# A change to a kernel

A Trainium2 kernel in raw Bass. Each change is traced through the code before it is run; then its result is given, and at the end why.

## The inputs

From the reference program:

~~~python
D_MODEL = 1024
BATCH = 1
SEQ = 256
DEPTH = 2
CTX_LEN = 256
GRID_W = 64
ROPE_BASE = 10000.0
NORM_EPS = 1e-6
LN_EPS = 1e-5
NEG_INF = -1e30
N_MOD = 9
FFN_RES = 0.5
D_FF = 2816
A_HEADS = 8
A_KV_HEADS = 2
A_HEAD_DIM = 64
A_WINDOW = 128
A_BLOCK = 128
B_CH = 512
B_KERNEL = 31
A_Q_W = A_HEADS * A_HEAD_DIM
A_KV_W = A_KV_HEADS * A_HEAD_DIM
AB_IN_W = A_Q_W + 2 * A_KV_W + 2 * B_CH
AB_OUT_W = A_Q_W + B_CH
C_HEADS = 8
C_Q_LORA = 256
C_KV_LORA = 256
C_NOPE = 128
C_ROPE = 64
C_V = 128
C_BLOCK = 128
kernel_name = "hybrid_prefix_dit_macaron_block"
_drawn_inputs = setup_inputs
def setup_inputs(seed: int = 0) -> dict:
    key = jax.random.key(seed)
    ks = jax.random.split(key, 32)
    f32 = jnp.float32
    n_even = (DEPTH + 1) // 2
    n_odd = DEPTH // 2
    def w(k, shape, fan_in, gain=1.0):
        return jax.random.normal(k, shape, f32) * (gain * fan_in ** -0.5)
    def ones_noise(k, shape):
        return 1.0 + 0.02 * jax.random.normal(k, shape, f32)
    def small(k, shape):
        return 0.02 * jax.random.normal(k, shape, f32)
    return {
        "x": jax.random.normal(ks[0], (BATCH, SEQ, D_MODEL), f32),
        "c": jax.random.normal(ks[1], (BATCH, D_MODEL), f32),
        "ctx": jax.random.normal(ks[2], (BATCH, CTX_LEN, D_MODEL), f32),
        "c_ctx": jax.random.normal(ks[3], (D_MODEL,), f32),
        "w_mod": w(ks[4], (DEPTH, D_MODEL, N_MOD * D_MODEL), D_MODEL, 0.5),
        "b_mod": small(ks[5], (DEPTH, N_MOD * D_MODEL)),
        "g_norm": ones_noise(ks[6], (DEPTH, 3, D_MODEL)),
        "ffn_w_in": w(ks[7], (DEPTH, 2, D_MODEL, 2 * D_FF), D_MODEL),
        "ffn_w_out": w(ks[8], (DEPTH, 2, D_FF, D_MODEL), D_FF),
        "ab_w_in": w(ks[9], (n_even, D_MODEL, AB_IN_W), D_MODEL),
        "a_sink": 0.5 * jax.random.normal(ks[10], (n_even, A_HEADS), f32),
        "b_w_dw": w(ks[11], (n_even, B_KERNEL, B_CH), B_KERNEL),
        "b_b_dw": small(ks[12], (n_even, B_CH)),
        "b_ln_g": ones_noise(ks[13], (n_even, B_CH)),
        "b_ln_b": small(ks[14], (n_even, B_CH)),
        "ab_w_out": w(ks[15], (n_even, AB_OUT_W, D_MODEL), AB_OUT_W),
        "c_w_dq": w(ks[16], (n_odd, D_MODEL, C_Q_LORA), D_MODEL),
        "c_g_q": ones_noise(ks[17], (n_odd, C_Q_LORA)),
        "c_w_uq": w(ks[18], (n_odd, C_Q_LORA, C_HEADS * (C_NOPE + C_ROPE)), C_Q_LORA),
        "c_w_dkv": w(ks[19], (n_odd, D_MODEL, C_KV_LORA + C_ROPE), D_MODEL),
        "c_g_kv": ones_noise(ks[20], (n_odd, C_KV_LORA)),
        "c_w_uk": w(ks[21], (n_odd, C_KV_LORA, C_HEADS * C_NOPE), C_KV_LORA),
        "c_w_uv": w(ks[22], (n_odd, C_KV_LORA, C_HEADS * C_V), C_KV_LORA),
        "c_w_o": w(ks[23], (n_odd, C_HEADS * C_V, D_MODEL), C_HEADS * C_V),
        "g_final": ones_noise(ks[24], (D_MODEL,)),
    }
def setup_inputs(seed=0):
    import zlib
    import numpy as np
    out = dict(_drawn_inputs(seed))
    spreads = {}
    factors = {'b_mod': 2.697,
     'g_norm': 8.0,
     'a_sink': 8.0,
     'b_b_dw': 28.725,
     'b_ln_g': 37.213,
     'b_ln_b': 41.964,
     'c_g_q': 8.0,
     'c_g_kv': 22.354,
     'g_final': 23.341}
    for name, (base, spread) in spreads.items():
        noise = np.random.default_rng([zlib.crc32(name.encode()), seed]).standard_normal(out[name].shape)
        drawn = base * np.exp(spread * noise) if base else spread * noise
        out[name] = __import__('jax').numpy.asarray(drawn.astype(out[name].dtype))
    for name, factor in factors.items():
        out[name] = (out[name] * factor).astype(out[name].dtype)
    return out
~~~

## The kernel

This version passes the check below. Parts that the changes do not touch are left out, as marked.

~~~python
from contextlib import ExitStack
import numpy as np
import concourse.bass as bass
from concourse import mybir
P = 128
D = 1024
DT = D // P
LAT, CTX = 256, 256
TOK = LAT + CTX
D_FF = 2816
GROUPS = (8, 8, 6)
SLAB = 2048
HALF = SLAB // 2
HEADS = 8
A_DIM, A_KV, B_CH, TAPS = 64, 2, 512, 31
CT = B_CH // P
PAD = TAPS // 2
NOPE, ROPE, C_V, LORA = 128, 64, 128, 256
N_MOD = 9
MODT = N_MOD * DT
GRID_W = 64
NORM_EPS, LN_EPS = 1e-6, 1e-5
NEG = -1e30
FFN_SLABS = sum(g + 4 for g in GROUPS)
W_FFN0 = 0
W_AB = W_FFN0 + FFN_SLABS
W_FFN1 = W_AB + 7 + 4
W_FFN2 = W_FFN1 + FFN_SLABS
W_MLA = W_FFN2 + FFN_SLABS
W_FFN3 = W_MLA + 6 + 4
N_SLABS = W_FFN3 + FFN_SLABS
FFN_W = (W_FFN0, W_FFN1, W_FFN2, W_FFN3)
FFN_STEPS = sum(GROUPS)
FFN_OUTS = 4 * len(GROUPS)
B_FFN = (0, FFN_OUTS + 4, 2 * FFN_OUTS + 4, 3 * FFN_OUTS + 8)
# ... lines 36 to 41 stand in the diff
NORM_BASE = {}
_n = 0
for _name in NORMS:
    NORM_BASE[_name] = _n
    _n += NORM_TILES.get(_name, DT)
RES = {"ffn0": 0, "ab": 1, "ffn1": 2, "ffn2": 3, "mla": 4, "ffn3": 5, "final": 6}
V_G, V_BMOD, V_GF = 0, 48, 48 + 2 * MODT
V_BDW = V_GF + DT
V_LNG = V_BDW + CT
V_LNB = V_LNG + CT
V_GQ = V_LNB + CT
V_GKV = V_GQ + 2
V_SINK = V_GKV + 2
V_WDW = V_SINK + HEADS
N_VEC = V_WDW + CT * TAPS
C_ID, C_MASK, C_COS, C_SIN = 0, P, 3 * P, 3 * P + LAT
N_CONST = C_SIN + LAT
def build(nc, tokens, cond, cond_cols, vecs, consts, wmod, wstream, out):
# ... lines 60 to 62 left out
    with ExitStack() as ctx:
# ... lines 64 to 89 left out
        modc = sb("modc", [P, 2, 2 * MODT])
# ... lines 91 to 94 left out
        gate = sb("gate", [P, 6, 2, DT])
# ... lines 96 to 140 left out
        mod_cols = sem("mod_cols")
# ... lines 142 to 162 left out
        glu_done = sem("glu_done")
        conv_op = sem("conv_op")
        tap_first = sem("tap_first")
# ... lines 166 to 177 left out
        pt_hi = sem("pt_hi")
        pt_lo = sem("pt_lo")
        pv_done = sem("pv_done")
        rdiag_ready = sem("rdiag_ready")
        v_copy = sem("v_copy")
        ot_hi = sem("ot_hi")
        ot_lo = sem("ot_lo")
        ln_sum = sem("ln_sum")
        ln_mean = sem("ln_mean")
        ln_cent = sem("ln_cent")
        stat_sq = sem("stat_sq")
        stat_add = sem("stat_add")
        stat_ready = sem("stat_ready")
# ... lines 191 to 201 stand in the diff
            return hi[:, i, a:b], lo[:, i, a:b]
        AB_PIECES = []
        for t in range(4):
            AB_PIECES.append((ps[t % 2 + 2 * (t // 2 % 2)], *cols(h_hi, h_lo, t), ((0, LAT),),
                              (slab_done, W_AB + 5 + t // 2)))
        AB_PIECES.append((ps[0], *cols(h_hi, h_lo, 4), ((0, LAT),), (step_done, 1)))
        AB_PIECES.append((ps[2], *cols(h_hi, h_lo, 5), (), (step_done, 2)))
        MLA_STEPS = [[("kr", 0)], [("q", 0), ("q", 1)], [("q", 2), ("q", 3)], [("q", 4), ("q", 5)]]
        MLA_STEPS += [[("kn", 2 * i), ("kn", 2 * i + 1)] for i in range(4)]
        MLA_STEPS += [[("v", 2 * i), ("v", 2 * i + 1)] for i in range(4)]
        MLA_SIGNAL, n_step = [], 2
        for i in range(len(MLA_STEPS)):
            ends = {1: W_MLA + 3, 3: W_MLA + 4, 7: W_MLA + 5, 11: W_MLA + 6}.get(i)
            if ends is None:
# ... lines 216 to 241 left out
        def units(order):
            found, at = [], 0
            for h, qts in order:
                found.append((h, qts, at))
                at += len(qts)
# ... lines 247 to 270 left out
        def _(sp):
            def slab(w, slot, wait=None):
                if wait is not None:
                    sp.wait_ge(lo_ready, wait)
                sp.dma_start(raw[:, slot], wstream[ds(w, 1)].rearrange("a p n -> p (a n)")) \
                  .then_inc(raw_loaded[slot], 16)
            def mod_tile(n, slot, wait=None):
                if wait is not None:
                    sp.wait_ge(mod_dots, wait)
                sp.dma_start(mring[:, slot], wmod[ds(n, 1)].rearrange("a p n -> p (a n)")) \
                  .then_inc(mod_loaded[slot], 16)
            sp.dma_start(ccol[:], cond_cols).then_inc(in_cond, 16)
            for n in range(4):
                mod_tile(n, n)
            sp.dma_start(xT[:], tokens).then_inc(in_tok, 16)
            sp.dma_start(cst[:], consts).then_inc(in_small, 16)
            sp.dma_start(vec[:], vecs).then_inc(in_small, 16)
            for n in range(4, MOD_FIRST):
                mod_tile(n, n % 4, n - 3)
                if n == MOD_FIRST - 5:
                    slab(0, 0)
            slab(1, 1)
            sp.dma_start(cb[:], cond.partition_broadcast(P)).then_inc(in_rows, 16)
            for w in range(2, 4):
# ... lines 295 to 300 stand in the diff
                        for k in range(2):
                            n = i * 4 + (n0 + 2 * j + k)
# ... lines 303 to 314 stand in the diff
                        if last_ffn:
                            sp.wait_ge(both_split, w + (j - 1 - W_FFN3))
                            slab(w + j, (w0 + j) % 2)
                        else:
                            slab(w + j, (w0 + j) % 2, w + (j - 1))
            assert (w1 - W_FFN3) % 2 == 0
            only(w1, W_FFN3 + 2)
            only(W_FFN3 + 2, N_SLABS, True)
            for k in range(DT):
                sp.wait_ge(y_ready, k + 1)
                sp.dma_start(out[:, k], spare[:, k * LAT:(k + 1) * LAT]).then_inc(stored, 16)
            sp.wait_ge(stored, 16 * DT)
        @block.gpsimd
        def _(pool):
            pool.memset(ones[:], 1.0).then_inc(gp_const, 1)
            pool.memset(ypad[:], 0.0).then_inc(gp_const, 1)
            def split_lo(w, slot, width=SLAB):
                pool.wait_ge(hi_ready, w + 1)
                pool.tensor_tensor(w_lo[:, slot, 0:width], raw[:, slot, 0:width],
                                   w_hi[:, slot, 0:width].bitcast(F32), ALU.subtract).then_inc(lo_ready, 1)
# ... lines 335 to 342 stand in the diff
                    pool.tensor_tensor(conv[:, c], conv[:, c], tap_slot(n), ALU.add).then_inc(tap_add, 1)
            def loop(first, end):
                with pool.Fori(first, end - 1, 2) as w:
                    for j in range(2):
                        split_lo(w + j, (first + j) % 2)
            loop(0, W_AB + 2)
            for c in range(7):
                split_lo(W_AB + 2 + c, (W_AB + c) % 2)
                add_taps(ADDS_AFTER[c], ADDS_AFTER[c + 1])
            add_taps(ADDS_AFTER[7], CONV_ADDS)
            loop(W_AB + 9, W_FFN3)
            with pool.Fori(W_FFN3, N_SLABS - 1, 2) as w:
# ... lines 355 to 360 left out
        def _(act):
            def split_hi(w, slot, base, i=None):
                value = 16 * (base // 2 + 1)
                act.wait_ge(raw_loaded[slot], value if i is None else i * 16 + value)
                act.activation(w_hi[:, slot], raw[:, slot], ACT.Copy).then_inc(hi_ready, 1)
            def squares(n, sl, t, nt, i=None):
                k = sl if i is None else i + sl
                act.wait_ge(ss_sum[t], k + (5 * n + 1 if t else 4 * n))
                m = 2 * sl + t if i is None else i * 2 + (2 * sl + t)
                src = xT[:, m, 0:nt] if i is None else xT[:, ds(m, 1), 0:nt].rearrange("p a n -> p (a n)")
# ... lines 371 to 388 left out
            def ffn(s, name, nt, next_norm, after_norm=None):
                modulated(name, (0, 2, 3, 5)[s], nt)
                if after_norm is not None:
                    after_norm()
                w, f, b = FFN_W[s], s * FFN_STEPS, B_FFN[s]
                for g, size in enumerate(GROUPS):
                    with act.Fori(0, size - 1, 2) as i:
                        for j in range(2):
                            act.wait_ge(slab_done, i + (w + j + 1))
                            act.wait_ge(raw_loaded[(w + j) % 2], i * 8 + 16 * ((w + j + 2) // 2 + 1))
                            act.activation(w_hi[:, (w + j) % 2], raw[:, (w + j) % 2],
                                           ACT.Copy).then_inc(hi_ready, 1)
                            act.activation(sil[:, (f + j) % 2, 0:nt], ps[2 * ((f + j) % 2)][:, 0:nt],
                                           ACT.Silu).then_inc(sil_ready, 1)
                            act.wait_ge(pair_free, i + (f + j + 3))
                            act.activation(h_hi[:, ds(i + j, 1), 0:nt].rearrange("p a n -> p (a n)"),
                                           prod[:, (f + j) % 2, 0:nt], ACT.Copy).then_inc(hhi_ready, 1)
                    w, f = w + size, f + size
                    last = g == len(GROUPS) - 1
                    def out_step(j, i=None, split=True):
                        k = (lambda x: x) if i is None else (lambda x: i + x)
                        if last:
                            act.wait_ge(out_free[0], k(b + j + 3))
                            squares(RES[next_norm], j, 0, nt, i)
                        if split:
                            act.wait_ge(slab_done, k(w + j + 1))
                            value = 16 * ((w + j + 2) // 2 + 1)
                            act.wait_ge(raw_loaded[(w + j) % 2], value if i is None else i * 8 + value)
                            act.activation(w_hi[:, (w + j) % 2], raw[:, (w + j) % 2],
                                           ACT.Copy).then_inc(hi_ready, 1)
                        if last:
                            act.wait_ge(out_free[1], k(b + j + 3))
                            squares(RES[next_norm], j, 1, nt, i)
                    if w + 4 == N_SLABS:
                        for j in range(4):
                            out_step(j, split=j < 2)
                    else:
                        with act.Fori(0, 3, 2) as i:
                            for j in range(2):
                                out_step(j, i)
                    w, b = w + 4, b + 4
# ... lines 430 to 442 left out
            def attention(units, u0, sink, factor, pt_hi_buf, out_to, beside=None):
                for i in range(len(units) + 5):
                    if i < len(units):
                        h, qts, at = units[i]
# ... lines 447 to 450 left out
                        for n, (_, _, c0, width) in enumerate(spans(qts)):
                            last = act.activation(probs[:, i % 3, c0:c0 + width], ps[S_BANK[i % 3]][:, c0:c0 + width],
                                                  ACT.Exp, bias=nmax[:, at + n:at + n + 1], scale=factor,
                                                  accum_out=den[:, at + n:at + n + 1])
                        last.then_inc(exp_done, 1)
                        if sink:
                            act.activation(esink[:, at:at + len(qts)], nmax[:, at:at + len(qts)], ACT.Exp,
                                           bias=vec[:, V_SINK + h:V_SINK + h + 1]).then_inc(sink_done, 1)
                    if beside is not None and i < len(units):
# ... lines 460 to 473 left out
            def mixer_out(w, b, nt, next_norm):
                for j in range(4):
                    for t in range(2):
                        act.wait_ge(out_free[t], b + j + 3)
                        squares(RES[next_norm], j, t, nt)
# ... lines 479 to 492 left out
            ffn(0, "ffn0", TOK, "ab", lambda: (
                act.wait_ge(in_rows, 16),
                act.activation(cb[:], cb[:], ACT.Silu).then_inc(cond_ready, 1)))
            modulated("ab", 1, TOK)
            def tap_products(first, last):
                for n in range(first, last):
                    c, tap = add_tap(n)
                    if n >= 3:
                        act.wait_ge(tap_add, n - 2)
                    act.activation(tap_slot(n).rearrange("p (v n) -> p v n", v=2), ypad[:, c, :, tap:tap + LAT],
                                   ACT.Copy, scale=vec[:, V_WDW + c * TAPS + tap:V_WDW + c * TAPS + tap + 1]) \
                       .then_inc(tap_prod, 1)
            w = W_AB
            for c in range(CT):
                act.wait_ge(slab_done, w + c + 1)
                split_hi(w + c + 2, (w + c) % 2, w + c + 2)
# ... lines 509 to 515 stand in the diff
                                   bias=vec[:, V_BDW + c:V_BDW + c + 1],
                                   scale=vec[:, V_WDW + c * TAPS:V_WDW + c * TAPS + 1]).then_inc(tap_first, 1)
                tap_products(ADDS_AFTER[c], ADDS_AFTER[c + 1])
            for j in range(N_AB):
                if j in (0, 2, 4):
                    x = w + 4 + j // 2
                    act.wait_ge(slab_done, x + 1)
                    split_hi(x + 2, x % 2, x + 2)
                if j == N_AB - 1:
                    act.wait_ge(slab_done, w + 7)
                    act.wait_ge(piece_lo, 4)
                    act.activation(full[:, 1], ps[1][:], ACT.Copy).then_inc(v_copy, 1)
                pieces(j, AB_PIECES[j])
                if j in (1, 3, 5):
                    tap_products(ADDS_AFTER[4 + j // 2], ADDS_AFTER[5 + j // 2])
            def ab_beside(i):
                n = ADDS_AFTER[7] + 2 * i
                if n < CONV_ADDS:
                    tap_products(n, min(n + 2, CONV_ADDS))
# ... lines 535 to 547 left out
            mixer_out(W_AB + 7, B_AB, TOK, "ffn1")
            ffn(1, "ffn1", TOK, "ffn2")
            ffn(2, "ffn2", TOK, "mla")
            modulated("mla", 4, TOK)
# ... lines 552 to 571 left out
            for i, parts in enumerate(MLA_STEPS):
# ... lines 573 to 575 left out
                if MLA_SIGNAL[i][0] is slab_done:
# ... lines 577 to 580 left out
            ffn(3, "ffn3", LAT, "final")
# ... lines 582 to 587 left out
        def _(dve):
# ... lines 589 to 600 left out
            def mod_store(n, done):
                dve.wait_ge(mod_dots, done)
                dve.tensor_copy(modc[:, :, ds(n, 4)], stage[:]).then_inc(mod_cols, 4)
                dve.wait_ge(mod_cols, done)
            def finalize(layer, place, parts=("shift", "scale", "gate")):
                s = 3 * layer + place
                base = layer * MODT + place * 3 * DT
                def summed(dst, c):
                    b = vec[:, V_BMOD + base + c * DT:V_BMOD + base + (c + 1) * DT]
                    return dve.tensor_tensor(dst, modc[:, :, base + c * DT:base + (c + 1) * DT],
                                             b.unsqueeze(1).to_broadcast([P, 2, DT]), ALU.add)
                if "shift" in parts:
                    link(summed(shift[:, s], 0))
                if "scale" in parts:
                    link(summed(mtmp[:], 1))
                    g = vec[:, V_G + s * DT:V_G + (s + 1) * DT].unsqueeze(1).to_broadcast([P, 2, DT])
                    link(dve.scalar_tensor_tensor(out=scale[:, s], in0=mtmp[:], scalar=1.0, in1=g,
                                                  op0=ALU.add, op1=ALU.mult))
                if "gate" in parts:
                    link(summed(mtmp[:], 2))
                    link(dve.tensor_scalar(gate[:, s], mtmp[:], 1.0 if place == 1 else 0.5, None, ALU.mult))
            def zero_sum(n):
                dve.memset(ss[:, 0], 0.0).then_inc(ss_sum[1], 1)
            def add_square(n, sl, t, nt, i=None):
                k = (lambda x: x) if i is None else (lambda x: i + x)
# ... lines 626 to 647 left out
            def norm_apply(name, bank, tiles, nt, src, dst_hi, dst_lo, context=None):
                base = NORM_BASE[name]
                dve.wait_ge(rstd_bc, CALL[name] + 1)
                for k in range(tiles + 1):
# ... lines 652 to 654 left out
                    if k >= 1:
                        e = k - 1
                        dve.wait_ge(nhi_ready, base + e + 1)
                        if context is not None:
# ... lines 659 to 662 left out
                    if context is not None and k < tiles:
# ... lines 664 to 668 left out
            def residual_norm(name, nt, modulation=None):
                rsqrt(name, NORM_BANK, nt, 1.0 / D, NORM_EPS)
                if modulation is not None:
                    modulation()
                s = ("ffn0", "ab", "ffn1", "ffn2", "mla", "ffn3").index(name)
                norm_apply(name, NORM_BANK, DT, nt, lambda k: xT[:, k, 0:nt], lambda k: a_hi[:, k, 0:nt],
                           lambda k: a_lo[:, k, 0:nt],
                           [lambda k, x=x: x[:, s, 1, k:k + 1] for x in (shift, scale)] if nt == TOK else None)
            def out_tiles(s, b, w, j, nt, i=None):
                k = (lambda x: x) if i is None else (lambda x: i + x)
                for t in range(2):
                    dve.wait_ge(*((slab_done, k(w + j + 1)) if t else (tile0_done, k(b + j + 1))))
                    bank = ps[OUTB + 2 * ((b + j) % 2) + t]
                    m = 2 * j + t if i is None else i * 2 + (2 * j + t)
                    for v in range(nt // LAT):
                        c = slice(v * LAT, (v + 1) * LAT)
                        if i is None:
                            x, g = xT[:, m, c], gate[:, s, v, m:m + 1]
                        else:
                            x, g = xT[:, ds(m, 1), c].rearrange("p a n -> p (a n)"), gate[:, s, v, ds(m, 1)]
                        last = dve.scalar_tensor_tensor(out=x, in0=bank[:, c], scalar=g, in1=x,
                                                        op0=ALU.mult, op1=ALU.add)
                    last.then_inc(out_free[t], 1)
            def split_lo2(w, slot, i=None):
# ... lines 693 to 701 stand in the diff
                phase = 0
                for g, size in enumerate(GROUPS):
                    with dve.Fori(0, size - 1, 2) as i:
                        for j in range(2):
                            slot = (f + j) % 2
                            if w >= W_FFN3:
                                split_lo2(w + j + 2, (w + j) % 2, i)
# ... lines 709 to 730 stand in the diff
                    if w + 4 == N_SLABS:
                        for j in range(4):
                            out_tiles(sub, b, w, j, nt)
                            if j < 2:
                                split_lo2(w + j + 2, (w + j) % 2)
                            add_square(RES[next_norm], j, 0, nt)
                            add_square(RES[next_norm], j, 1, nt)
                        continue
                    with dve.Fori(0, 3, 2) as i:
                        for j in range(2):
# ... lines 741 to 756 stand in the diff
                return n0
            def rotate(src, dst):
                sw, t1, t2 = sq[:, 0, 0:LAT], sq[:, 0, LAT:TOK], sq[:, 1, 0:LAT]
                dve.stream_shuffle(sw, src, [(i + 16) % 32 for i in range(32)])
                link(dve.tensor_tensor(t1, src, cos, ALU.mult))
                link(dve.tensor_tensor(t2, sw, sin, ALU.mult))
                return dve.tensor_tensor(dst, t1, t2, ALU.add)
            def pieces(j, piece):
                src, hi, lo, runs, (s, value) = piece
                dve.wait_ge(s, value)
                if runs:
                    r = ROPE_INDEX[j]
                    if len(runs) == 1:
                        dve.wait_ge(rope_ctx, CTX_INDEX[j] + 1)
                    for n, (c0, c1) in enumerate(runs):
                        ins = rotate(src[:, c0:c1], full[:, r % 2, c0:c1])
                        if n == len(runs) - 1:
                            ins.then_inc(rope_full, 1)
                        else:
                            link(ins)
                    whole = full[:, r % 2]
                else:
                    whole = src[:]
                dve.wait_ge(piece_hi, j + 1)
# ... lines 781 to 787 stand in the diff
                    if tap == 0:
                        ins = dve.tensor_scalar(acc, x, col, vec[:, V_BDW + c:V_BDW + c + 1], ALU.mult, ALU.add)
                    else:
                        dve.wait_ge(conv_op, n)
                        ins = dve.scalar_tensor_tensor(out=acc, in0=x, scalar=col, in1=acc,
                                                       op0=ALU.mult, op1=ALU.add)
                    ins.then_inc(conv_op, 1)
            def attention(units, u0, sink, factor, pt_hi_buf, pt_lo_buf, out_to, beside=None):
                for i in range(len(units) + 6):
                    if i < len(units):
                        h, qts, at = units[i]
                        b = slice(at, at + len(qts))
                        dve.wait_ge(scores_done, u0 + i + 1)
# ... lines 801 to 808 left out
                    if 1 <= i < len(units) + 1:
                        e = i - 1
                        h, qts, at = units[e]
                        b = slice(at, at + len(qts))
# ... lines 813 to 819 left out
                        for n in range(len(qts)):
                            last = dve.tensor_scalar(rdiag[:, e % 2, n], ident, rinv[:, at + n:at + n + 1], None,
                                                     ALU.mult)
                        last.then_inc(rdiag_ready, 1)
                    if beside is not None and i < len(units):
# ... lines 825 to 837 left out
            def mixer_out(s, w, b, nt, next_norm):
                zero_sum(RES[next_norm])
                for j in range(4):
# ... lines 841 to 843 left out
                    add_square(RES[next_norm], j, 0, nt)
                    add_square(RES[next_norm], j, 1, nt)
# ... lines 846 to 848 left out
            dve.memset(unread[:], 0.0).then_inc(mod_first, MOD_FIRST + 1)
# ... lines 850 to 853 left out
            def mod_to_rows(c):
                dve.wait_ge(mod_dots, DT * (c + 1))
                dve.tensor_copy(work[0:2, 2 * c], ps[2 * c][0:2, :])
                dve.tensor_copy(work[0:2, 2 * c + 1], ps[2 * c + 1][0:2, :]).then_inc(mod_rows, 1)
            mod_to_rows(0)
            def first_modulation():
                mod_to_rows(1)
                for c in range(2):
                    dve.wait_ge(mod_turned, c + 1)
                    dve.tensor_copy(modc[:, :, c * DT:(c + 1) * DT],
                                    ps[OUTB + c][:, 0:2 * DT].rearrange("p (m v) -> p v m", v=2)).then_inc(mod_cols, DT)
                dve.wait_ge(mod_cols, MOD_FIRST)
# ... lines 866 to 894 stand in the diff
                    dve.tensor_tensor(ss[:, 0], ss[:, 0], ss[:, 1], ALU.add).then_inc(ln_sum, 1)
                if i in (LN_UNIT + 2, LN_UNIT + 3):
                    dve.wait_ge(ln_mean, 1)
                    for c in (0, 1) if i == LN_UNIT + 2 else (2, 3):
                        dve.scalar_tensor_tensor(out=conv[:, c], in0=ps[LN_BANK][:], scalar=-1.0 / B_CH,
                                                 in1=conv[:, c], op0=ALU.mult, op1=ALU.add).then_inc(ln_cent, 1)
                if i == LN_UNIT + 4:
                    dve.wait_ge(stat_sq, 2)
                    dve.tensor_tensor(ss[:, 0], sq[:, 0], sq[:, 1], ALU.add).then_inc(stat_add, 1)
                if i == LN_UNIT + 5:
                    dve.wait_ge(stat_sq, 4)
                    link(dve.tensor_tensor(ss[:, 1], sq[:, 0], sq[:, 1], ALU.add))
                    dve.wait_ge(stat_add, 1)
                    dve.tensor_tensor(ss[:, 0], ss[:, 0], ss[:, 1], ALU.add).then_inc(stat_add, 1)
                if i == LN_UNIT + 6:
                    rsqrt("ln", LN_BANK, TOK, 1.0 / B_CH, LN_EPS)
# ... lines 911 to 923 stand in the diff
            rsqrt("cq", NORM_BANK, LAT, 1.0 / LORA, NORM_EPS)
            dve.wait_ge(lat_copy, 2)
            norm_apply("cq", NORM_BANK, 2, LAT, lambda k: spare[:, k * LAT:(k + 1) * LAT],
                       lambda k: l_hi[:, 0, k * LAT:(k + 1) * LAT], lambda k: l_lo[:, 0, k * LAT:(k + 1) * LAT])
            rsqrt("ckv", NORM_BANK + 1, TOK, 1.0 / LORA, NORM_EPS)
            dve.wait_ge(lat_copy, 4)
            norm_apply("ckv", NORM_BANK + 1, 2, TOK, lambda k: spare[:, (1 + k) * TOK:(2 + k) * TOK],
                       lambda k: l_hi[:, 1 + k], lambda k: l_lo[:, 1 + k])
            for j in range(len(MLA_PIECES)):
                pieces(N_AB + j, MLA_PIECES[j])
            attention(MLA_UNITS, len(AB_UNITS), False, (NOPE + ROPE) ** -0.5, *MLA_PT, mla_out)
            mixer_out(4, W_MLA + 6, B_MLA, LAT, "ffn3")
            ffn(3, "ffn3", LAT, "final")
# ... lines 937 to 944 left out
        def _(pe):
# ... lines 946 to 951 left out
            def two_tiles(slot, banks, nt, name=None):
                for k in range(DT):
                    if name is not None:
# ... lines 955 to 971 left out
            def residual_norm(name, nt):
                n = RES[name]
                pe.wait_ge(ss_sum[1], 5 * n + 5)
                token_sum(name, NORM_BANK, ss[:, 0], nt)
            def out_slab(b, slot, j, kt, hi, lo, nt, w, i=None, waits=None):
                k0 = (lambda x: x) if i is None else (lambda x: i + x)
# ... lines 978 to 980 left out
                for t in range(2):
                    pe.wait_ge(out_free[t], k0(b + j + 1))
                    for k in range(kt):
                        if waits is not None and t == 0:
# ... lines 985 to 989 left out
            def ffn(s, name, nt):
                if s:
                    residual_norm(name, nt)
                w, f, b = FFN_W[s], s * FFN_STEPS, B_FFN[s]
                for g, size in enumerate(GROUPS):
                    with pe.Fori(0, size - 1, 2) as i:
                        for j in range(2):
                            pe.wait_ge(lo_ready, i + (w + j + 1))
                            if w >= W_FFN3:
                                pe.wait_ge(lo2_ready, i + (w + j + 1 - W_FFN3))
                            pe.wait_ge(pair_free, i + (f + j + 1))
                            p = (f + j) % 2
                            two_tiles((w + j) % 2, (2 * p, 2 * p + 1), nt,
                                      name if g == 0 and j == 0 else None).then_inc(slab_done, 1)
                    w, f = w + size, f + size
                    def hidden(k, f=f, size=size):
                        if k >= size - 4:
                            pe.wait_ge(hid_ready, f - size + k + 1)
                    with pe.Fori(0, 3, 2) as i:
                        for j in range(2):
                            out_slab(b, (w + j) % 2, j, size, h_hi, h_lo, nt, w, i, hidden if j == 0 else None)
                    w, b = w + 4, b + 4
            def attention(units, u0, chunks, mask, v, pt_buf, beside=None):
                for i in range(len(units) + 5):
# ... lines 1014 to 1027 left out
                    if beside is not None and i < len(units):
                        beside(i)
                    if i >= 5 and i % 2:
# ... lines 1031 to 1037 left out
                        for k in range(tiles):
                            at = [x[p % 2].rearrange("p a n -> p (a n)")[:, 2 * k * n:2 * (k + 1) * n]
                                  for x in pt_buf]
                            last = passes(ps[O_BANK[p % 2]][:, 0:2 * n], *v(h, qts[0][1] // P + k), *at,
# ... lines 1042 to 1067 left out
            for n in range(MOD_FIRST):
# ... lines 1069 to 1074 left out
                if n == MOD_FIRST - 5:
                    pe.wait_ge(ss_sum[1], 5)
                    token_colsum(NORM_BANK, ss[:, 0], TOK)
                if n == MOD_FIRST - 2:
                    token_spread("ffn0", NORM_BANK, TOK)
                if n in (DT + 2, MOD_FIRST - 1):
                    turn_modulation(0 if n < MOD_FIRST - 1 else 1)
            pe.wait_ge(act_const, 2)
            ffn(0, "ffn0", TOK)
            residual_norm("ab", TOK)
            w = W_AB
            for c in range(6):
                pe.wait_ge(lo_ready, w + c + 1)
                if 2 <= c < 6:
                    pe.wait_ge(glu_done, c - 1)
                two_tiles((w + c) % 2, (2 * (c % 2), 2 * (c % 2) + 1), TOK,
                          "ab" if c == 0 else None).then_inc(slab_done, 1)
# ... lines 1092 to 1129 left out
            ffn(1, "ffn1", TOK)
            ffn(2, "ffn2", TOK)
            residual_norm("mla", TOK)
            w = W_MLA
            pe.wait_ge(lo_ready, w + 1)
            two_tiles(w % 2, (0, 1), LAT, "mla").then_inc(slab_done, 1)
# ... lines 1136 to 1204 left out
            ffn(3, "ffn3", LAT)
            residual_norm("final", LAT)
# ... lines 1207 to 1209 left out
def _ffn_slabs(w_in, w_out):
# ... lines 1211 to 1213 left out
    slabs, at = [], 0
    for size in GROUPS:
        slabs.append(gate_up[:, at:at + size].transpose(1, 2, 0, 3).reshape(size, P, SLAB))
        part = w_out[:, :, at:at + size].reshape(4, 2, P, size * P).transpose(0, 2, 1, 3).reshape(4, P, 2 * size * P)
# ... lines 1218 to 1220 left out
        at += size
# ... lines 1222 to 1225 left out
def _stream(ffn_w_in, ffn_w_out, ab_w_in, ab_w_out, c_w_dq, c_w_uq, c_w_dkv, c_w_uk, c_w_uv, c_w_o):
# ... lines 1227 to 1238 left out
    mla = [_pairs(c_w_dq, DT), _pairs(c_w_dkv[:, :LORA], DT),
# ... lines 1240 to 1243 left out
    slabs = (_ffn_slabs(ffn_w_in[0, 0], ffn_w_out[0, 0]) + [_pairs(wab, DT), _pairs(ab_w_out, DT)]
             + _ffn_slabs(ffn_w_in[0, 1], ffn_w_out[0, 1]) + _ffn_slabs(ffn_w_in[1, 0], ffn_w_out[1, 0])
             + mla + _ffn_slabs(ffn_w_in[1, 1], ffn_w_out[1, 1]))
# ... lines 1247 to 1263 left out
def kernel(x, c, ctx, c_ctx, w_mod, b_mod, g_norm, ffn_w_in, ffn_w_out, ab_w_in, a_sink, b_w_dw, b_b_dw,
# ... lines 1265 to 1273 left out
    taps = b_w_dw[0].reshape(TAPS, CT, P).transpose(2, 1, 0).reshape(P, CT * TAPS)
    vecs = np.concatenate([_columns(g_norm), _columns(b_mod), _columns(g_final), _columns(b_b_dw), _columns(b_ln_g),
                           _columns(b_ln_b), _columns(c_g_q), _columns(c_g_kv),
                           np.broadcast_to(a_sink, (P, HEADS)), taps], axis=1)
    arrays = {
# ... lines 1279 to 1283 left out
        "wmod": np.concatenate([_tiles(w_mod[0][:, :MOD_FIRST * P], DT, D).transpose(0, 2, 1, 3).reshape(-1, P, D),
                                w_mod.transpose(0, 2, 1).reshape(2 * MODT, P, D)[MOD_FIRST:]], axis=0),
# ... lines 1286 to 1296 left out
~~~

## The check

Each version is built for the chip and then run in the instruction-level simulator with its race detector on. The run must end, and the outputs must be finite and agree with the reference within bounds. A version can fail by a data race, a semaphore race, a deadlock, NaN or inf, wrong values, a read of memory that it has not written, or a refusal by the build. The simulator fills memory that was never written with NaN and refuses most reads of bytes that still belong to an earlier tile. The race detector takes semaphore waits and drains, with what follows from them, as order. Queue order serves between TensorE's matmuls and transposes, except in the row-tile case below; on another engine it does not order a compute instruction's write after an earlier compute instruction's read, whatever the distance. It also counts as data races, when nothing orders them, two engines on one PSUM bank and 32-partition quadrant, reads included; two matmuls from different row tiles of one tiling mode into one bank and quadrant; and two Pool instructions in which different Q7 cores both read or both write the same 16 partitions, the cores being counted from each operand's start partition. A wait on an engine's compute instruction covers its earlier compute instructions. Most reads of SBUF or PSUM bytes last written under another tensor's name are refused, padding included.

## Change 1, to the kernel above

~~~diff
--- before.py
+++ after.py
@@ -36,6 +36,8 @@
 B_AB = FFN_OUTS
 B_MLA = 3 * FFN_OUTS + 4
 MOD_FIRST = 2 * DT
+MOD_STEPS = FFN_SLABS - 4
+MOD_PHASES = ((0, 1, 2, 3, 4), (0, 1, 2, 3, 4), (1,), ())
 NORMS = ("ffn0", "ab", "ln", "ffn1", "ffn2", "mla", "cq", "ckv", "ffn3", "final")
 NORM_TILES = {"ln": 4, "cq": 2, "ckv": 2}
 CALL = {n: i for i, n in enumerate(NORMS)}
@@ -191,11 +193,16 @@
         lat_copy = sem("lat_copy")
         y_ready = sem("y_ready")
         stored = sem("stored")
-        CONV_ADDS = 2 * (TAPS - 1)
-        ADDS_AFTER = (0, 0, 5, 11, 17, 23, 29, 35)
-        TAPS_AFTER = (0, 14, 28, 42, 56)
+        OWN_TAPS = 13
+        CONV_OPS = 2 * TAPS + OWN_TAPS
+        CONV_ADDS = 2 * TAPS - 1 - OWN_TAPS
+        ADDS_AFTER = (0, 0, 4, 8, 12, 16, 20, 24)
+        TAPS_AFTER = (0, 13, 26, 39, 52)
+        TAPS_PIECE = {1: 8, 3: 8, 4: 3, 5: 4}
+        def own_tap(n):
+            return (0, 2, 3)[n // TAPS], n % TAPS
         def add_tap(n):
-            return 1 + 2 * (n // (TAPS - 1)), n % (TAPS - 1) + 1
+            return (1, n + 1) if n < TAPS - 1 else (3, n - (TAPS - 1) + OWN_TAPS)
         def tap_slot(n):
             return (ss[:, 0], ss[:, 1], diag[:].rearrange("p a n -> p (a n)"))[n % 3]
         def cols(hi, lo, i, a=0, b=TOK):
@@ -295,6 +302,9 @@
                 slab(w, w % 2, w - 1)
             for j in range(4):
                 mod_tile(MOD_FIRST + j, j, MOD_FIRST + j - 3)
+            def plain(w0, w2):
+                for w in range(w0, w2):
+                    slab(w, w % 2, w - 1)
             def both(w0, n0, turns):
                 with sp.Fori(0, turns) as i:
                     for j in range(2):
@@ -303,12 +313,24 @@
                             mod_tile(n, 2 * j + k, n - 3)
                         w = i * 2 + (w0 + j)
                         slab(w, (w0 + j) % 2, w - 1)
-            both(4, MOD_FIRST + 4, 17)
-            for w in range(38, W_FFN1 + 4):
-                slab(w, w % 2, w - 1)
-            left = 2 * MODT - (MOD_FIRST + 4 + 68)
-            both(W_FFN1 + 4, MOD_FIRST + 4 + 68, left // 4)
-            w1 = W_FFN1 + 4 + left // 2
+            both(4, MOD_FIRST + 4, MOD_STEPS // 2 - 1)
+            plain(W_FFN0 + 2 + MOD_STEPS, W_FFN1 + 4)
+            n0 = MOD_FIRST + 2 * MOD_STEPS
+            for j in range(4):
+                mod_tile(n0 + j, j, n0 + j - 3)
+            both(W_FFN1 + 4, n0 + 4, MOD_STEPS // 2 - 1)
+            plain(W_FFN1 + 2 + MOD_STEPS, W_FFN2 + 2 + GROUPS[0])
+            n0 += 2 * MOD_STEPS
+            for j in range(4):
+                mod_tile(n0 + j, j, n0 + j - 3)
+            plain(W_FFN2 + 2 + GROUPS[0], W_FFN2 + 4 + GROUPS[0])
+            for j in range(2):
+                for k in range(2):
+                    n = n0 + 4 + 2 * j + k
+                    mod_tile(n, 2 * j + k, n - 3)
+                plain(W_FFN2 + 4 + GROUPS[0] + j, W_FFN2 + 5 + GROUPS[0] + j)
+            w1 = W_FFN2 + 6 + GROUPS[0]
+            assert n0 + 8 == 2 * MODT
             def only(w0, w2, last_ffn=False):
                 with sp.Fori(w0, w2 - 1, 2) as w:
                     for j in range(2):
@@ -335,8 +357,10 @@
             def add_taps(first, last):
                 for n in range(first, last):
                     c, tap = add_tap(n)
-                    if tap == 1:
-                        pool.wait_ge(tap_first, c // 2 + 1)
+                    if n == 0:
+                        pool.wait_ge(tap_first, 1)
+                    if n == TAPS - 1:
+                        pool.wait_ge(conv_op, CONV_OPS)
                     pool.wait_ge(tap_prod, n + 1)
                     if n >= 1:
                         pool.wait_ge(tap_add, n)
@@ -509,7 +533,7 @@
                 if c >= 2:
                     act.wait_ge(glu_done, c - 1)
                 act.activation(sil[:, c % 2], ps[2 * (c % 2) + 1][:], ACT.Sigmoid).then_inc(glu_sig, 1)
-                if c % 2:
+                if c == 1:
                     act.wait_ge(glu_done, c + 1)
                     act.wait_ge(normed, NORM_BASE["ab"] + DT)
                     act.activation(conv[:, c].rearrange("p (v n) -> p v n", v=2), ypad[:, c, :, 0:LAT], ACT.Identity,
@@ -693,9 +717,10 @@
                 dve.wait_ge(hi_ready, w + 1 if i is None else i + (w + 1))
                 dve.tensor_tensor(w_lo[:, slot, HALF:SLAB], raw[:, slot, HALF:SLAB],
                                   w_hi[:, slot, HALF:SLAB].bitcast(F32), ALU.subtract).then_inc(lo2_ready, 1)
-            def ffn(s, name, nt, next_norm, mods=0, n0=0, modulation=None, after_first=None):
+            def ffn(s, name, nt, next_norm, n0=0, modulation=None, finals=()):
                 residual_norm(name, nt, modulation)
-                if mods:
+                mods = MOD_PHASES[s]
+                if s == 0:
                     dve.wait_ge(cond_ready, 2)
                 sub = (0, 2, 3, 5)[s]
                 w, f, b = FFN_W[s], s * FFN_STEPS, B_FFN[s]
@@ -709,22 +734,23 @@
                             dve.wait_ge(sil_ready, i + (f + j + 1))
                             dve.tensor_tensor(prod[:, slot, 0:nt], sil[:, slot, 0:nt], ps[2 * slot + 1][:, 0:nt],
                                               ALU.mult).then_inc(pair_free, 1)
-                            if phase < mods:
+                            if phase in mods:
                                 mod_dot(2 * j, i * 8 + 16 * (n0 // 4 + 1), i * 2 + (n0 + 2 * j))
                             dve.wait_ge(hhi_ready, i + (f + j + 1))
                             hi = h_hi[:, ds(i + j, 1), 0:nt].rearrange("p a n -> p (a n)").bitcast(F32)
                             lo = h_lo[:, ds(i + j, 1), 0:nt].rearrange("p a n -> p (a n)")
                             dve.tensor_tensor(lo, prod[:, slot, 0:nt], hi, ALU.subtract).then_inc(hid_ready, 1)
-                            if phase < mods:
+                            if phase in mods:
                                 mod_dot(2 * j + 1, i * 8 + 16 * (n0 // 4 + 1), i * 2 + (n0 + 2 * j + 1))
-                        if phase < mods:
+                        if phase in mods:
                             mod_store(i * 2 + n0, i * 2 + (n0 + 4))
-                    if phase < mods:
+                    if phase in mods:
                         n0 += 2 * size
                     phase += 1
                     w, f = w + size, f + size
-                    if g == 0 and after_first is not None:
-                        after_first(n0)
+                    if g < len(finals) and finals[g]:
+                        dve.wait_ge(mod_cols, n0)
+                        finalize(*finals[g])
                     last = g == len(GROUPS) - 1
                     if last:
                         zero_sum(RES[next_norm])
@@ -741,16 +767,16 @@
                             out_tiles(sub, b, w, j, nt, i)
                             if w >= W_FFN3:
                                 split_lo2(w + j + 2, (w + j) % 2, i)
-                            if phase < mods:
+                            if phase in mods:
                                 mod_dot(2 * j, i * 8 + 16 * (n0 // 4 + 1), i * 2 + (n0 + 2 * j))
                             if last:
                                 add_square(RES[next_norm], j, 0, nt, i)
                                 add_square(RES[next_norm], j, 1, nt, i)
-                            if phase < mods:
+                            if phase in mods:
                                 mod_dot(2 * j + 1, i * 8 + 16 * (n0 // 4 + 1), i * 2 + (n0 + 2 * j + 1))
-                        if phase < mods:
+                        if phase in mods:
                             mod_store(i * 2 + n0, i * 2 + (n0 + 4))
-                    if phase < mods:
+                    if phase in mods:
                         n0 += 8
                     phase += 1
                     w, b = w + 4, b + 4
@@ -781,7 +807,7 @@
                 dve.tensor_tensor(lo, whole, hi.bitcast(F32), ALU.subtract).then_inc(piece_lo, 1)
             def conv_taps(first, last):
                 for n in range(first, last):
-                    c, tap = 2 * (n // TAPS), n % TAPS
+                    c, tap = own_tap(n)
                     x = ypad[:, c, :, tap:tap + LAT]
                     acc = conv[:, c].rearrange("p (v n) -> p v n", v=2)
                     col = vec[:, V_WDW + c * TAPS + tap:V_WDW + c * TAPS + tap + 1]
@@ -866,29 +892,27 @@
                 dve.wait_ge(in_small, 32)
                 finalize(0, 0, ("shift", "scale"))
                 link(dve.tensor_scalar(nsink[:], vec[:, V_SINK:V_SINK + HEADS], -1.0, None, ALU.mult))
-            def first_gate(n):
-                dve.wait_ge(mod_cols, n)
-                finalize(0, 0, ("gate",))
-            n0 = ffn(0, "ffn0", TOK, "ab", 6, MOD_FIRST, first_modulation, first_gate)
+            n0 = ffn(0, "ffn0", TOK, "ab", MOD_FIRST, first_modulation, ((0, 0, ("gate",)), (0, 1)))
             dve.wait_ge(mod_cols, n0)
-            finalize(0, 1)
+            residual_norm("ab", TOK)
             finalize(0, 2)
-            residual_norm("ab", TOK)
             dve.wait_ge(gp_const, 2)
             for c in range(CT):
                 dve.wait_ge(glu_sig, c + 1)
                 dve.tensor_tensor(ypad[:, c, :, PAD:PAD + LAT], ps[2 * (c % 2)][:].rearrange("p (v n) -> p v n", v=2),
                                   sil[:, c % 2].rearrange("p (v n) -> p v n", v=2), ALU.mult).then_inc(glu_done, 1)
-                if c % 2 == 0:
-                    dve.wait_ge(glu_done, c + 1)
+                dve.wait_ge(glu_done, c + 1)
                 conv_taps(TAPS_AFTER[c], TAPS_AFTER[c + 1])
+            at = TAPS_AFTER[4]
             for j in range(N_AB):
                 pieces(j, AB_PIECES[j])
-                if j == 1:
-                    conv_taps(TAPS_AFTER[4], 2 * TAPS)
+                taps = TAPS_PIECE.get(j, 0)
+                conv_taps(at, at + taps)
+                at += taps
+            assert at == CONV_OPS
             def ab_beside(i):
                 if i == LN_UNIT:
-                    dve.wait_ge(conv_op, 2 * TAPS)
+                    dve.wait_ge(conv_op, CONV_OPS)
                     dve.wait_ge(tap_add, CONV_ADDS)
                     link(dve.tensor_tensor(ss[:, 0], conv[:, 0], conv[:, 1], ALU.add))
                     link(dve.tensor_tensor(ss[:, 1], conv[:, 2], conv[:, 3], ALU.add))
@@ -911,13 +935,12 @@
             attention(AB_UNITS, 0, True, A_DIM ** -0.5, *AB_PT, ab_out, ab_beside)
             norm_apply("ln", LN_BANK, CT, TOK, lambda k: conv[:, k], lambda k: a_hi[:, 4 + k], lambda k: a_lo[:, 4 + k])
             mixer_out(1, W_AB + 7, B_AB, TOK, "ffn1")
-            n0 = ffn(1, "ffn1", TOK, "ffn2", 5, n0)
+            n0 = ffn(1, "ffn1", TOK, "ffn2", n0, None, ((), (1, 0), (1, 1)))
+            n0 = ffn(2, "ffn2", TOK, "mla", n0)
             assert n0 == 2 * MODT
-            dve.wait_ge(mod_cols, n0)
-            for place in range(3):
-                finalize(1, place)
-            ffn(2, "ffn2", TOK, "mla")
             residual_norm("mla", TOK)
+            dve.wait_ge(mod_cols, 2 * MODT)
+            finalize(1, 2)
             for i, nt in ((0, LAT), (1, TOK)):
                 dve.wait_ge(stat_sq, CT + 2 * i + 2)
                 dve.tensor_tensor(ss[:, i, 0:nt], sq[:, 0, 0:nt], sq[:, 1, 0:nt], ALU.add).then_inc(stat_ready, 1)
~~~

### Trace

1. Hunks in order.
 - Constants: `MOD_STEPS` = 34-4 = 30, and `MOD_PHASES`.
 - Conv split: `OWN_TAPS`, `CONV_OPS`, `CONV_ADDS`, `ADDS_AFTER`, `TAPS_AFTER`, `TAPS_PIECE`, `own_tap`, `add_tap`.
 - SP: order of `mod_tile` and `slab` DMAs (`mring`, `raw`; waits on `mod_dots`, `lo_ready`).
 - Pool `add_taps`: waits on `tap_first`, `conv_op`.
 - Act: the `c % 2` branch becomes `c == 1`, so chunk 3 loses its first tap, its `glu_done` 4 wait and its `normed` wait.
 - DVE `ffn`: phases by tuple, `finals`, `mod_cols` wait.
 - DVE `conv_taps`: uses `own_tap`.
 - DVE main: `finalize` calls moved, `glu_done` wait on every c, taps spread over pieces 1, 3, 4, 5.
 - DVE tail: `ffn(2)` gets `n0`; `finalize(1, 2)` stands after `residual_norm("mla")`.

2. Tile counts. Phases per FFN have 8, 4, 8, 4, 6, 4 steps. Phases 0–4 give 30 steps, or 60 tiles. FFN0 runs `n0` 16→76 and FFN1 76→136. FFN2 does phase 1 only: 4 steps, 8 tiles, 144 = 2*72. `assert n0 == 2 * MODT` holds.

3. SP slab sequence. W_AB=34, W_FFN1=45, W_FFN2=79, W_MLA=113, W_FFN3=123.
 - `both(4, 20, 14)` loads slabs 4..31 and tiles 20..75; `plain(32, 49)` follows, then tiles 76..79.
 - `both(49, 80, 14)` loads slabs 49..76 and tiles 80..135; `plain(77, 89)` follows, then tiles 136..139.
 - Then come slabs 89, 90; tiles 140, 141; slab 91; tiles 142, 143; slab 92.
 - `w1` = 93, and 93-123 = -30 is even, so the assert and the slot parity hold. No slab or tile is missing or doubled.

4. Load counts. `mod_dot` waits for `i*8 + 16*(n0//4+1)`. Every phase start (16, 32, 40, 56, 64, 76, 92, 100, 116, 124, 136) divides by 4. Phase 4 of FFN0, i=4: 16*17+32 = 16*19, and tile 72 is the 19th load of slot 0. FFN2, n0=136: the 35th load, tile 136. These agree.

5. Can SP deadlock? In `both`, tile 20+2s+1 waits `mod_dots` 18+2s, that is, step s dotted; slab 4+s comes after. Steps s+1..s+3 already have their slabs and tiles, so the engines advance.
 - Between FFNs, slab 48 waits `lo_ready` 47 (slab 46), split after slab 44 is done, before any FFN1 step. Tiles 76..79 follow, in time for step 0.
 - FFN2: tiles 136..139 follow slab 88, which needs slab 86 split (slab 84 done), before phase 1 at slab 87. Slabs 89, 90 need only slabs 85, 86 done. Tiles 140, 141 wait for `mod_dots` 138, made at slab 87's step. Slab 91 waits `lo_ready` 90, slab 89's split after slab 87. Tiles 142, 143 wait for 140, from slab 88's step. No cycle.
 - Slot overwrite: tile n waits `n - 3`, so tile n-4 has been read.

6. Are modulation columns complete at each `finalize`?
 - (0,0) gate reads 16..23; wait 32.
 - (0,1) reads 24..47; wait at g=1: 16+16+8+16 = 56.
 - (0,2) reads 48..71; wait 76.
 - (1,0) reads 72..95; wait 76+40 = 116.
 - (1,1) reads 96..119; wait 136.
 - (1,2) reads 120..143; wait 144.

 All covered, since `mod_cols` starts at 16 and grows by 4.

7. Are the results ready for readers? `residual_norm("ab")` reads index 1, finished in FFN0. "ffn1" reads 2, finished before the AB conv. "ffn2" reads 3 and "mla" 4, both finished in FFN1. "ffn3" and its gate read 5, finished before MLA attention. `gate[:, 0]` is written before the first `out_tiles`. `mtmp` is reused only behind `link`, whose body is left out, as are Act's `modulated` waits; the printed writes all stand earlier on DVE than the norm results Act needs.

8. `if s == 0: dve.wait_ge(cond_ready, 2)` drops the FFN1 wait. `cb` is not rewritten later in printed lines, so one wait serves.

9. Conv arithmetic. `own_tap`: n 0..30 chunk 0, 31..61 chunk 2, 62..74 chunk 3 taps 0..12. `add_tap`: n 0..29 chunk 1 taps 1..30; n=30..47 gives chunk 3 taps 13..30. Chunk 1 tap 0 is Act's `tap_first`. Each tap occurs once. `TAPS_AFTER[4]`=52 plus 8+8+3+4 = 75 = `CONV_OPS`. Bias for chunk 3 comes with tap 0 through `tensor_scalar` and `V_BDW + c`.

10. Reads of `ypad`. DVE n=31 falls in c=2 (26..38), behind `glu_done` 3; n=62 falls in piece 3, behind `glu_done` 4. The wait now stands on every c.
 Act's first read of `ypad[:, 3]` is product n=30, in `ab_beside(3)` (24+6). The removed Act wait on `glu_done` 4 is the suspicion. Act has by then passed `act.wait_ge(piece_lo, 4)` at j = N_AB-1, and `piece_lo` is raised by DVE after its whole c loop. A wait on an engine's compute instruction covers its earlier compute instructions, so the read is ordered.

11. Other cover of the removed wait. `sil[:, 1]` at c=3 is still guarded by `glu_done` 2. PE's chunk 5, into banks 2 and 3, waits `glu_done` 4 (`c - 1`), so DVE's read of `ps[2]` at c=3 is over. Chunk 4 writes banks 0 and 1 only. Act's piece 0 then touches `ps[0]`, a different bank from `ps[2]`.

12. `conv[:, 3]`: DVE now writes tap 0 at n=62, not Act. Earlier users, if the norm scratch shares those bytes, precede DVE's `glu_sig` and `glu_done` waits. Successive taps wait `conv_op` n. Pool n=30 waits `conv_op` 75, so its read-modify-write follows all 13. LN then waits `conv_op` 75 and `tap_add` 48, which covers both writers and, through `tap_first`, Act's chunk 1.

13. Can Pool block at n=30? It has split through W_AB+8 and added 24..29. DVE reaches 75 after piece 5; the printed waits of pieces 0 to 5 include `slab_done` up to W_AB+6, `rope_ctx`, `step_done` 2 and `piece_hi` 6; Act issues piece 5 before attention. Act first depends on that add at n=33 (`tap_add` 31), `ab_beside(4)`. No cycle on printed lines; PE's step lines are left out.
 Earlier pacing: Act c=1 makes 0..3, n=3 needing add 0. Pool has split W_AB+3, whose high half Act issued before. Likewise 4..7, 8..11, then 12..15, 16..19, 20..23 after pieces 1, 3, 5. The tail 24..47 needs units 0..11, one fewer than the old 35..59 needed.

14. Slots `n % 3`: product n waits `tap_add` n-2, so add n-3 has read it. DVE's LN write to `ss[:, 0]` follows `tap_add` 48.

15. Weighing. No fault is found. The riskiest new access is Act's read of `ypad[:, 3]` without `glu_done` 4, closed by `act.wait_ge(piece_lo, 4)`; next is Pool's takeover of `conv[:, 3]`, closed by `pool.wait_ge(conv_op, CONV_OPS)`. Remaining doubt lies in the omitted lines. The forecast is a pass.

Verdict before the run: it passes the check (chance of passing: 83 in 100).

### Result

The version passed the check.

## Why change 1 passed

A near version read memory that it had not written, or went out of bounds:

~~~text
RuntimeError: Attempt to read data for sbuf tensor modc (id: 27) accessed memory that's partially uninitialized
~~~

From that version to this one (the hunks that bear on the fault; 5 others are left out):

~~~diff
--- before.py
+++ after.py
@@ -742,5 +749,5 @@
                     phase += 1
                     w, f = w + size, f + size
-                    if g < len(finals):
+                    if g < len(finals) and finals[g]:
                         dve.wait_ge(mod_cols, n0)
                         finalize(*finals[g])
@@ -927,5 +936,5 @@
             norm_apply("ln", LN_BANK, CT, TOK, lambda k: conv[:, k], lambda k: a_hi[:, 4 + k], lambda k: a_lo[:, 4 + k])
             mixer_out(1, W_AB + 7, B_AB, TOK, "ffn1")
-            n0 = ffn(1, "ffn1", TOK, "ffn2", n0, None, ((1, 0), (1, 1)))
+            n0 = ffn(1, "ffn1", TOK, "ffn2", n0, None, ((), (1, 0), (1, 1)))
             n0 = ffn(2, "ffn2", TOK, "mla", n0)
             assert n0 == 2 * MODT
~~~

The easiest place to break is the pairing of each `finalize` with the FFN group after which its columns exist. `finalize(1, 0)` reads `modc` columns 72..95, and `finalize(1, 1)` reads 96..119. FFN1 starts at `n0` = 76 and reaches 92 after group 0, 116 after group 1 and 136 after group 2.

The empty first entry in `((), (1, 0), (1, 1))` moves the two calls to groups 1 and 2, where 116 covers 95 and 136 covers 119. The test `and finals[g]` skips group 0.

The near version passed `((1, 0), (1, 1))`. After group 0 it waited for `mod_cols` 92 and then read through column 95. Columns 92..95 were not yet stored, which fits the message's "partially uninitialized" on `modc`. The reader is likely `summed` in `finalize(1, 0)`, since the message names the tensor but not the instruction. The wait could not help: `dve.wait_ge(mod_cols, n0)` asks for the columns made so far, not for those the call reads. The next call would also have been short, at 116 against 119 (not run).

The rule comes from the code's column ranges and from the message: every column must be written before `summed` reads it.

On a chip. No chip run of this version is shown, and a pass in the simulator leaves that open.

The trace in hindsight. The forecast was right. Step 6 decided it: it set each `finalize` range that it lists against its wait, including 116 for columns 72..95.

Step 5 is false where it says "Steps s+1..s+3 already have their slabs and tiles". The slabs are issued, but while SP waits at tile 21+2s only tiles through 20+2s are: both for step s+1 and one of step s+2's two. Its conclusion survives, because that tile waits only for step s.

Steps 7, 8 and 13 leaned on left-out lines (`link`, Act's `modulated`, uses of `cb`, PE's steps), and step 12 on a conditional about scratch sharing. The pass shows no checker fault there in this run. It also bears out the removed `glu_done` wait and Pool's later adds to `conv[:, 3]`.

To carry over. When parameter preparation moves into a loop that is still producing its columns, compare the last column each call reads with the count stored at that point; a wait on the running count does not prove that the call's range is complete.
